# A change to a kernel

A Trainium2 kernel in Tile. Each change is traced through the code before it is run; then its result is given, and at the end why.

## The inputs

From the reference program:

~~~python
D_MODEL = 1024
BATCH = 1
SEQ = 512
DEPTH = 1
D_MIX = D_MODEL
D_CONV = 512
N_CONV_GROUPS = 8
CONV_WIDTH = 3
N_HEADS = 8
HEAD_DIM = 64
D_ATTN = N_HEADS * HEAD_DIM
D_IN = 3 * D_CONV + 3 * D_ATTN
MOBA_BLOCK = 256
MOBA_TOPK = 3
Q_CHUNK = 64
N_GROUPS = 4
EXPERTS_PER_GROUP = 8
N_EXPERTS = N_GROUPS * EXPERTS_PER_GROUP
TOP_K_INNER = 2
D_EXPERT = 512
DISPATCH_BLOCK = 256
PLE_DIM = 256
LN_EPS = 1e-5
DEEPNORM_ALPHA = (2 * DEPTH) ** 0.25
DEEPNORM_BETA = (8 * DEPTH) ** -0.25
kernel_name = "hymba_conv_moba_hmoe_deepnorm"
_drawn_inputs = setup_inputs
def setup_inputs(seed: int = 0) -> dict:
    key = jax.random.key(seed)
    ks = jax.random.split(key, 20)
    f32 = jnp.float32
    nrm = lambda k, shape, sc: jax.random.normal(k, shape, f32) * sc
    L = DEPTH
    return {
        "x": nrm(ks[0], (BATCH, SEQ, D_MODEL), 1.0),
        "p": nrm(ks[1], (DEPTH, BATCH, SEQ, PLE_DIM), 1.0),
        "w_in": nrm(ks[2], (L, D_MODEL, D_IN), D_MODEL ** -0.5),
        "w_conv": nrm(ks[3], (L, CONV_WIDTH, D_CONV), CONV_WIDTH ** -0.5),
        "w_out": nrm(ks[4], (L, D_MIX, D_MODEL), D_MIX ** -0.5 * DEEPNORM_BETA),
        "ln1_g": 1.0 + nrm(ks[5], (L, D_MODEL), 0.02),
        "ln1_b": nrm(ks[6], (L, D_MODEL), 0.02),
        "w_router_g": nrm(ks[7], (L, D_MODEL, N_GROUPS), D_MODEL ** -0.5),
        "b_router_g": nrm(ks[8], (L, N_GROUPS), 0.01),
        "w_router_e": nrm(ks[9], (L, D_MODEL, N_EXPERTS), D_MODEL ** -0.5),
        "b_router_e": nrm(ks[10], (L, N_EXPERTS), 0.01),
        "w_gate": nrm(ks[11], (L, N_EXPERTS, D_MODEL, D_EXPERT), D_MODEL ** -0.5),
        "w_up": nrm(ks[12], (L, N_EXPERTS, D_MODEL, D_EXPERT), D_MODEL ** -0.5),
        "w_down": nrm(ks[13], (L, N_EXPERTS, D_EXPERT, D_MODEL), D_EXPERT ** -0.5 * DEEPNORM_BETA),
        "w_ple_gate": nrm(ks[14], (L, D_MODEL, D_MODEL), D_MODEL ** -0.5),
        "w_ple_proj": nrm(ks[15], (L, PLE_DIM, D_MODEL), PLE_DIM ** -0.5 * DEEPNORM_BETA),
        "ln2_g": 1.0 + nrm(ks[16], (L, D_MODEL), 0.02),
        "ln2_b": nrm(ks[17], (L, D_MODEL), 0.02),
    }
def setup_inputs(seed=0):
    import zlib
    import numpy as np
    out = dict(_drawn_inputs(seed))
    spreads = {}
    factors = {'b_router_g': 21.743, 'b_router_e': 8.0, 'ln2_g': 8.181, 'ln2_b': 8.22}
    for name, (base, spread) in spreads.items():
        noise = np.random.default_rng([zlib.crc32(name.encode()), seed]).standard_normal(out[name].shape)
        drawn = base * np.exp(spread * noise) if base else spread * noise
        out[name] = __import__('jax').numpy.asarray(drawn.astype(out[name].dtype))
    for name, factor in factors.items():
        out[name] = (out[name] * factor).astype(out[name].dtype)
    return out
~~~

## The kernel

This version passes the check below. Parts that the changes do not touch are left out, as marked.

~~~python
from collections import deque
from contextlib import ExitStack
import concourse.bass as bass
import concourse.tile as tile
from concourse import mybir
from concourse._compat import with_exitstack
F32 = mybir.dt.float32
F32R = mybir.dt.float32r
BF16 = mybir.dt.bfloat16
I32 = mybir.dt.int32
U32 = mybir.dt.uint32
AF = mybir.ActivationFunctionType
ALU = mybir.AluOpType
AX = mybir.AxisListType
P = 128
T = 512
NT = T // P
D = 1024
KD = D // P
NH = 8
HD = 64
NE = 32
EPG = 8
FE = 512
CAP = 64
NBLK = T // CAP
GE = 4
NG = NE // GE
NP = NE // 2
ALPHA = 2.0 ** 0.25
EPS = 1e-5
NEG = -1.0e30
SEL = 1024.0
N_SLOTS = 22
PLE_EARLY, PLE_TO = 3, 14
C_ID = 0
C_TRI = C_ID + P
C_MASK = C_TRI + P
C_IOTA = C_MASK + P
C_EIOTA = C_IOTA + CAP
C_SMOD = C_EIOTA + NE
C_KEY = C_SMOD + 1
C_KE = C_KEY + (NBLK - 1) * NE
C_KO = C_KE + (NBLK - 1) * NE
C_END = C_KO + (NBLK - 1) * NE
class Big:
    def __init__(self, s, t):
        self.s, self.t = s, t
def quarter(t, i):
    return t[:, i * 512:(i + 1) * 512]
class Slots:
    def __init__(self, pool, n):
        self.pool, self.q, self.n = pool, deque(range(n)), 0
    def take(self, shape, dtype=F32):
        s = self.q.popleft()
        self.n += 1
        return Big(s, self.pool.tile(list(shape), dtype, tag=f"u{s}", name=f"big{self.n}"))
    def give(self, *bigs):
        for b in bigs:
            self.q.append(b.s)
    def left(self):
        return len(self.q)
@with_exitstack
def hybrid_moe_layer_kernel(ctx: ExitStack, tc: tile.TileContext, xT, xtok, pT, w_in, w_conv, w_out, ln1, w_r,
# ... lines 65 to 67 left out
    cpool = ctx.enter_context(tc.tile_pool(name="cpool", bufs=1))
    upool = ctx.enter_context(tc.tile_pool(name="upool", bufs=1))
    spool = ctx.enter_context(tc.tile_pool(name="spool", bufs=2))
    psum = ctx.enter_context(tc.tile_pool(name="psum", bufs=1, space=bass.MemoryType.PSUM))
    slots = Slots(upool, N_SLOTS)
    banks = {"mm": 2, "s": 3, "y": 2, "z": 1}
    def ps(tag):
        return psum.tile([P, 512], F32, tag=tag, name=f"ps_{tag}", bufs=banks[tag])
    def sm(name, shape, dtype=F32, bufs=2):
        return spool.tile(list(shape), dtype, tag=name, name=name, bufs=bufs)
    def split(hi, lo, raw):
        nc.scalar.copy(hi, raw)
        nc.vector.tensor_sub(lo, raw, hi.bitcast(F32))
    def mm3(o, ah, al, bh, bl, first, last):
        nc.tensor.matmul(o, ah, bh, start=first, stop=False)
        nc.tensor.matmul(o, ah, bl, start=False, stop=False)
        nc.tensor.matmul(o, al, bh, start=False, stop=last)
    queue = deque()
    loaded = {}
    def pump(reserve, ahead=99):
        while queue and slots.left() > reserve and len(loaded) < ahead:
            key, src, shape = queue.popleft()
            b = slots.take(shape)
            t = b.t
            nc.sync.dma_start(t, src)
            loaded[key] = b
    def need(key):
        while key not in loaded:
            pump(slots.left() - 1)
        return loaded.pop(key)
    cs = cpool.tile([P, C_END], F32, name="cs")
    wconv = cpool.tile([P, 4, 3], F32, name="wconv")
    wr = cpool.tile([P, KD, 36], F32, name="wr")
    br = cpool.tile([36, 1], F32, name="br")
    ident = cs[:, C_ID:C_ID + P]
    iota = cs[:, C_IOTA:C_IOTA + CAP]
    eiota = cs[:, C_EIOTA:C_EIOTA + NE]
    smod = cs[:, C_SMOD:C_SMOD + 1]
    identb = cpool.tile([P, P], BF16, name="identb")
    trib = cpool.tile([P, P], BF16, name="trib")
    maskb = cpool.tile([P, P], BF16, name="maskb")
    onesb = cpool.tile([P, P], BF16, name="onesb")
    lnc = cpool.tile([P, 2], F32, name="lnc")
    nc.gpsimd.memset(onesb, 1.0)
    nc.gpsimd.memset(lnc[:, 0:1], EPS)
    nc.gpsimd.memset(lnc[:, 1:2], -0.5)
    order = [6, 8, 10, 7, 9, 11, 0, 2, 4, 1, 3, 5]
    xr = [slots.take([P, 4, T]) for _ in range(2)]
    w0 = slots.take([P, KD, 256])
    first = [(0, 1), (1, 2), (2, 4), (4, 6), (6, 8)]
    for k, e in first:
        nc.sync.dma_start(xr[k // 4].t[:, k % 4:k % 4 + e - k], xT[:, k:e])
        nc.sync.dma_start(w0.t[:, k:e], w_in[order[0]][:, k:e])
    for c in order[1:]:
        queue.append((("w", c), w_in[c], [P, KD, 256]))
    pump(0, 2)
    nc.sync.dma_start(cs, cst)
    nc.sync.dma_start(wconv, w_conv)
    nc.sync.dma_start(wr, w_r)
    nc.sync.dma_start(br, b_r)
    for j in (2, 3):
        queue.append((("wo", j), w_out[j], [P, 2, D]))
    for j in range(2):
        queue.append((("x", j), xtok[j], [P, 2, D]))
# ... lines 132 to 164 left out
    att = {}
    ybank = {}
    def head_tiles(half):
        u = [slots.take([P, 4 * T], F32R) for _ in range(3)]
        for h in range(4):
            heads[4 * half + h] = [quarter(u[i].t, h) for i in range(3)]
        heads[("u", half)] = u
    def put_q(hp, o):
        for h in range(2):
            r, z = slice(64 * h, 64 * h + 64), slice(64 - 64 * h, 128 - 64 * h)
            q = heads[2 * hp + h][0]
            nc.scalar.activation(q[r], o[r], AF.Copy, scale=HD ** -0.5)
            nc.vector.scalar_tensor_tensor(q[z], o[r], HD ** -0.5, q[r].bitcast(F32), op0=ALU.mult, op1=ALU.subtract)
    def put_k(hp, o):
        for h in range(2):
            r, z = slice(64 * h, 64 * h + 64), slice(64 - 64 * h, 128 - 64 * h)
            _, kh, kl = heads[2 * hp + h]
            nc.scalar.copy(kh[r], o[r])
            nc.scalar.copy(kh[z], o[r])
            nc.vector.tensor_sub(kl[r], o[r], kh[r].bitcast(F32))
            nc.vector.tensor_sub(kl[z], o[r], kh[r].bitcast(F32))
    def att_scores(n):
        hp, i = divmod(n, 4)
        ks, kn = (i + 1) * P, max(i + 1, 2) * P
        s = [ps("s") for _ in range(2)]
        for h in range(2):
            q, kh, kl = heads[2 * hp + h]
            nc.tensor.matmul(s[h][:, 0:kn], q[:, i * P:ks], kh[:, 0:kn], start=True, stop=False)
            nc.tensor.matmul(s[h][:, 0:kn], q[:, i * P:ks], kl[:, 0:kn], start=False, stop=False)
            nc.tensor.matmul(s[h][:, i * P:ks], identb, maskb, start=False, stop=True)
        nm, den, rden = sm("nm", [P, 2]), sm("den", [P, 2]), sm("rden", [P, 2])
        buf = slots.take([P, 4 * T])
        pr = [quarter(buf.t, h) for h in range(2)]
        for h in range(2):
            nc.vector.tensor_reduce(nm[:, h:h + 1], s[h][:, 0:ks], axis=AX.X, op=ALU.max, negate=True)
            nc.scalar.activation(pr[h][:, 0:ks], s[h][:, 0:ks], AF.Exp, bias=nm[:, h:h + 1],
                                 accum_out=den[:, h:h + 1])
        nc.vector.reciprocal(rden, den)
        for h in range(2):
            nc.gpsimd.tensor_scalar(pr[h][:, 0:ks], pr[h][:, 0:ks], rden[:, h:h + 1], None, op0=ALU.mult)
        att[n] = buf
    def att_turn(n):
        i = n % 4
        buf = att[n]
        for h in range(2):
            pr, pt = quarter(buf.t, h), quarter(buf.t, 2 + h)
            t = ps("y")
            for j in range(i + 1):
                nc.tensor.transpose(t[:, j * P:(j + 1) * P], pr[:, j * P:(j + 1) * P], ident)
            (nc.scalar.copy if h else nc.vector.tensor_copy)(pt[:, 0:(i + 1) * P], t[:, 0:(i + 1) * P])
    def att_values(n):
        hp, i = divmod(n, 4)
        buf = att.pop(n)
        pts = [quarter(buf.t, 2 + h) for h in range(2)]
        if i == 0:
            ybank[hp] = ps("z")
        y = ybank[hp]
        for j in range(i + 1):
            for h in range(2):
                c = (2 * hp + h) * HD
                nc.tensor.matmul(y[64 * h:64 * h + 64, i * P:(i + 1) * P], vt.t[:, j, c:c + HD],
                                 pts[h][:, j * P:(j + 1) * P], start=(j == 0), stop=(j == i))
        slots.give(buf)
        if i == 3 and hp % 2:
            slots.give(*heads[("u", hp // 2)])
        if i == 3:
            nc.scalar.copy(yah.t[:, hp], y)
            nc.vector.tensor_sub(yal.t[:, hp], y, yah.t[:, hp].bitcast(F32))
    pos = [0, 0, 0]
    def att_step(limit):
        a, b, c = pos
        if a < limit:
            att_scores(a)
            pos[0] += 1
        if b < a:
            att_turn(b)
            pos[1] += 1
        if c < b:
            att_values(c)
            pos[2] += 1
    ych = ycl = None
    held = {}
    done_units = 0
    def conv(m):
        bc, hps = held[m // 2], held.pop(("h", m))
        b, c = quarter(bc.t, m % 2), quarter(bc.t, 2 + m % 2)
        ub = held["u"].t
        u = ub[:, (m % 2) * 1024:(m % 2) * 1024 + T + 2]
        nc.gpsimd.memset(u[:, 0:2], 0.0)
        nc.vector.tensor_mul(u[:, 2:2 + T], c, hps)
        nc.vector.tensor_scalar(c, u[:, 0:T], wconv[:, m, 0:1], None, op0=ALU.mult)
        nc.vector.scalar_tensor_tensor(c, u[:, 1:1 + T], wconv[:, m, 1:2], c, op0=ALU.mult, op1=ALU.add)
        nc.vector.scalar_tensor_tensor(c, u[:, 2:2 + T], wconv[:, m, 2:3], c, op0=ALU.mult, op1=ALU.add)
# ... lines 258 to 262 left out
    woh, wol = {}, {}
    def load_wo(j):
        raw = need(("wo", j))
        woh[j], wol[j] = slots.take([P, 2, D], F32R), slots.take([P, 2, D], F32R)
        split(woh[j].t, wol[j].t, raw.t)
        slots.give(raw)
    def ready_chunk(ci):
        raw = need(("w", order[ci]))
        h, l = slots.take([P, KD, 256], F32R), slots.take([P, KD, 256], F32R)
        split(h.t, l.t, raw.t)
        slots.give(raw)
        ready[ci] = (h, l)
# ... lines 275 to 291 left out
            pair = [ps("mm") for _ in range(2)]
# ... lines 293 to 301 left out
                o = ps("mm")
# ... lines 303 to 315 left out
                o = ps("mm")
# ... lines 317 to 335 left out
    def project(tt, half, yh, yl, js):
        o = ps("mm")
        ts, cs_ = slice(tt * P, (tt + 1) * P), slice(half * 512, (half + 1) * 512)
        for k in range(4):
            j, r = js[k // 2], k % 2
            mm3(o, yh.t[:, k, ts], yl.t[:, k, ts], woh[j].t[:, r, cs_], wol[j].t[:, r, cs_], k == 0, k == 3)
        return o
    xres = [need(("x", j)) for j in range(2)]
    def row(tt, half=None):
        t = xres[tt // 2].t[:, tt % 2]
        return t if half is None else t[:, half * 512:(half + 1) * 512]
    for tt in range(NT):
# ... lines 348 to 355 left out
    def norm(t, st, g, b):
        mv, rs = sm("mv", [P, 2]), sm("rs", [P, 1])
        nc.vector.bn_aggr(mv, st)
        nc.gpsimd.tensor_tensor(rs, mv[:, 1:2], lnc[:, 0:1], op=ALU.add)
        nc.gpsimd.tensor_tensor(rs, rs, lnc[:, 1:2], op=ALU.pow)
        nc.vector.scalar_tensor_tensor(t, t, mv[:, 0:1], g, op0=ALU.subtract, op1=ALU.mult)
        nc.vector.scalar_tensor_tensor(t, t, rs, b, op0=ALU.mult, op1=ALU.add)
    x1h = [slots.take([P, 2, D], F32R) for _ in range(2)]
    x1l = [slots.take([P, 2, D], F32R) for _ in range(2)]
    x1T = [slots.take([P, KD, 2 * P]) for _ in range(2)]
    ln1t = need(("ln1",))
    rm = cpool.tile([P, NT, NE], F32, name="rm")
    rmb = cpool.tile([P, NT, NE], BF16, name="rmb")
    mb = cpool.tile([P, NT, NE], BF16, name="mb")
    wtok = cpool.tile([P, NT, NE], F32, name="wtok")
    def mix_row(tt):
        st = sm("st", [P, 2, 6])
        for half in range(2):
            o = project(tt, half, ych, ycl, (0, 1))
            r = row(tt, half)
            nc.vector.tensor_add(r, r, o)
            nc.vector.bn_stats(st[:, half], r)
        norm(row(tt), st, ln1t.t[:, 0:D], ln1t.t[:, D:2 * D])
    def turn_row(tt):
        t = row(tt)
        for q in range(2):
            o = ps("y")
            for k in range(4):
                c = 4 * q + k
                nc.tensor.transpose(o[:, k * P:(k + 1) * P], t[:, c * P:(c + 1) * P], ident)
            nc.scalar.copy(x1T[tt // 2].t[:, 4 * q:4 * q + 4, (tt % 2) * P:(tt % 2 + 1) * P],
                           o.rearrange("p (k n) -> p k n", k=4))
        h, l = x1h[tt // 2].t[:, tt % 2], x1l[tt // 2].t[:, tt % 2]
        nc.scalar.copy(h, t)
        (nc.vector if tt == NT - 1 else nc.gpsimd).tensor_sub(l, t, h.bitcast(F32))
    def scale_row(tt):
        nc.scalar.activation(row(tt), row(tt), AF.Copy, scale=ALPHA)
    def logits(tt):
        o = ps("z")
        for k in range(KD):
            nc.tensor.matmul(o[0:36, 0:P], wr[:, k], x1T[tt // 2].t[:, k, (tt % 2) * P:(tt % 2 + 1) * P],
                             start=(k == 0), stop=(k == KD - 1))
        lt = sm("lt", [36, P])
        nc.scalar.activation(lt, o[0:36, 0:P], AF.Identity, bias=br)
        o = ps("s")
        nc.tensor.transpose(o[:, 0:36], lt, ident[0:36, 0:36])
        return o
    def route(tt, o):
        lg, le = sm("lg", [P, 8]), sm("le", [P, 4, EPG])
        nc.gpsimd.memset(lg[:, 4:8], NEG)
        nc.vector.tensor_copy(lg[:, 0:4], o[:, 0:4])
        m8, i8, gf = sm("m8", [P, 8]), sm("i8", [P, 8], U32), sm("gf", [P, 1])
        nc.vector.max(m8, lg)
        nc.vector.max_index(i8, m8, lg)
        nm, eg, sg = sm("nmg", [P, 1]), sm("eg", [P, 4]), sm("sg", [P, 1])
        nc.vector.tensor_scalar(nm, m8[:, 0:1], -1.0, None, op0=ALU.mult)
        nc.scalar.activation(eg, lg[:, 0:4], AF.Exp, bias=nm, accum_out=sg)
        nc.vector.tensor_copy(gf, i8[:, 0:1])
        g4 = sm("g4", [P, 4])
        nc.vector.tensor_scalar(g4, eiota[:, 0:4], gf, None, op0=ALU.is_equal)
        nc.vector.tensor_mul(le, o[:, 4:36].rearrange("p (g e) -> p g e", g=4), g4[:, :, None].to_broadcast([P, 4, EPG]))
        l8 = sm("l8", [P, EPG])
        nc.vector.tensor_reduce(l8, le.rearrange("p g e -> p e g"), axis=AX.X, op=ALU.add)
        n8, j8, jf = sm("n8", [P, 8]), sm("j8", [P, 8], U32), sm("jf", [P, 2])
        nc.vector.max(n8, l8)
        nc.vector.max_index(j8, n8, l8)
        dl, tw, w2 = sm("dl", [P, 1]), sm("tw", [P, 1]), sm("w2", [P, 2])
        nc.vector.tensor_sub(dl, n8[:, 1:2], n8[:, 0:1])
        nc.scalar.activation(tw, dl, AF.Exp)
        nc.vector.tensor_copy(jf, j8[:, 0:2])
        nc.vector.scalar_tensor_tensor(jf, gf.to_broadcast([P, 2]), float(EPG), jf, op0=ALU.mult, op1=ALU.add)
        m1 = sm("m1", [P, NE])
        nc.vector.tensor_scalar(m1, eiota, jf[:, 0:1], None, op0=ALU.is_equal)
        nc.vector.scalar_tensor_tensor(mb[:, tt], eiota, jf[:, 1:2], m1, op0=ALU.is_equal, op1=ALU.add)
        dn = sm("dn", [P, 1])
        nc.vector.scalar_tensor_tensor(dn, tw, 1.0, sg, op0=ALU.add, op1=ALU.mult)
        nc.vector.reciprocal(w2[:, 0:1], dn)
        nc.vector.tensor_mul(w2[:, 1:2], w2[:, 0:1], tw)
        w1t = sm("w1t", [P, NE])
        nc.vector.tensor_scalar(m1, m1, w2[:, 0:1], None, op0=ALU.mult)
        nc.vector.tensor_scalar(w1t, eiota, jf[:, 1:2], w2[:, 1:2], op0=ALU.is_equal, op1=ALU.mult)
        nc.vector.tensor_add(wtok[:, tt], m1, w1t)
    def rank(tt):
        r = ps("s")
        nc.tensor.matmul(r[:, 0:NE], trib, mb[:, tt], start=True, stop=(tt == 0))
        for t2 in range(tt):
            nc.tensor.matmul(r[:, 0:NE], onesb, mb[:, t2], start=False, stop=(t2 == tt - 1))
        nc.vector.scalar_tensor_tensor(rm[:, tt], mb[:, tt], SEL, r[:, 0:NE], op0=ALU.mult, op1=ALU.add)
        nc.vector.tensor_scalar(rmb[:, tt], rm[:, tt], -SEL, None, op0=ALU.add)
    ple = {}
    def ple_task(n):
        c, tt = divmod(n, NT)
        if n == 0:
            ple["pt"], ple["pp"] = need(("pt",)), need(("pp",))
        if tt == 0:
            ple["pg"] = need(("pg", c))
        cc = slice(c * 256, (c + 1) * 256)
        o = ps("s")
        for k in range(KD):
            nc.tensor.matmul(o[:, 0:256], x1T[tt // 2].t[:, k, (tt % 2) * P:(tt % 2 + 1) * P], ple["pg"].t[:, k],
                             start=(k == 0), stop=(k == KD - 1))
            if k % 2:
                yield 0.9
        for k in range(2):
            nc.tensor.matmul(o[:, 256:512], ple["pt"].t[:, k, tt * P:(tt + 1) * P], ple["pp"].t[:, k, cc],
                             start=(k == 0), stop=(k == 1))
        if tt == 3:
            slots.give(ple["pg"])
            if c == 3:
                slots.give(ple["pt"], ple["pp"], *x1T)
        s = sm("ps", [P, 256])
        nc.scalar.activation(s, o[:, 0:256], AF.Sigmoid)
        nc.vector.tensor_mul(s, s, o[:, 256:512])
        r = row(tt)[:, cc]
        nc.gpsimd.tensor_tensor(r, r, s, op=ALU.add)
        yield 0.9
    def ple_run(t):
        for _ in ple_task(t):
            pass
    mix_row(0)
    mix_row(1)
    turn_row(0)
    lg0 = logits(0)
    mix_row(2)
    route(0, lg0)
    scale_row(0)
    turn_row(1)
    lg1 = logits(1)
    mix_row(3)
    slots.give(ych, ycl, ln1t, *(w[j] for j in (0, 1) for w in (woh, wol)))
    route(1, lg1)
    scale_row(1)
    turn_row(2)
    lg2 = logits(2)
    rank(0)
    rank(1)
    ple_run(0)
    route(2, lg2)
    scale_row(2)
    turn_row(3)
    ple_run(1)
    lg3 = logits(3)
    rank(2)
    route(3, lg3)
    scale_row(3)
    ple_run(2)
    rank(3)
    pump(4)
    cnt = ps("z")
    for tt in range(NT):
        nc.tensor.matmul(cnt[:, 0:NE], onesb, mb[:, tt], start=(tt == 0), stop=(tt == NT - 1))
    keys = cpool.tile([P, NBLK - 1, NE], F32, name="keys")
    for b in range(1, NBLK):
        nc.vector.tensor_scalar(keys[:, b - 1], cnt[:, 0:NE], float(CAP * b), None, op0=ALU.is_gt)
    nx, nxi = sm("nx", [P, 1]), cpool.tile([P, 1], I32, name="nxi")
    nc.vector.tensor_reduce(nx, keys, axis=AX.XY, op=ALU.add)
    nc.vector.tensor_copy(nxi, nx)
    def gather_piece(xe, pt, k, n):
        o = ps("s")
        for i, (tt, src) in enumerate((tt, s) for tt in range(NT) for s in (x1h, x1l)):
            nc.tensor.matmul(o[:, 0:n], src[tt // 2].t[:, tt % 2, k * P:(k + 1) * P], pt[:, tt],
                             start=(i == 0), stop=(i == 2 * NT - 1))
        (nc.scalar.copy if k % 2 else nc.vector.tensor_copy)(xe[:, k], o[:, 0:n])
    def slot_weights(ws, sel, wcol, n):
        o = ps("z")
        for tt in range(NT):
            nc.tensor.matmul(o[0:n * CAP, 0:n], sel(tt).bitcast(F32), wcol(tt), start=(tt == 0), stop=(tt == NT - 1))
        for i in range(n):
            r = slice(i * CAP, (i + 1) * CAP)
            nc.vector.tensor_copy(ws[r, 0:1], o[r, i:i + 1])
    def place(t, cols, n):
        o = ps("s")
        m = n * CAP
        for tt in range(NT):
            for i in range(n):
                nc.tensor.matmul(o[i * CAP:(i + 1) * CAP, tt * P:(tt + 1) * P],
                                 cols(tt)[:, i:i + 1].to_broadcast([P, CAP]), identb, start=True, stop=True)
        nc.vector.tensor_scalar(t[0:m], o[0:m], smod[0:m], None, op0=ALU.is_equal)
    def gate_up(o, k, xs, ws):
        for a in range(2):
            for i, (x, w) in enumerate(zip(xs, ws)):
                nc.tensor.matmul(o[a][i * CAP:(i + 1) * CAP], x, w[:, a * FE:(a + 1) * FE],
                                 start=(k == 0), stop=(k == KD - 1))
    def swiglu(s, h, o, ws, n):
        m = n * CAP
        nc.scalar.activation(s[0:m, 0:FE], o[0][0:m], AF.Sigmoid)
        nc.vector.tensor_mul(s[0:m, 0:FE], s[0:m, 0:FE], o[0][0:m])
        nc.vector.scalar_tensor_tensor(h[0:m, 0:FE], s[0:m, 0:FE], ws[0:m, 0:1], o[1][0:m], op0=ALU.mult, op1=ALU.mult)
    def turn_hidden(h, n):
        m = n * CAP
        o = ps("z")
        for f in range(4):
            nc.tensor.transpose(o[:, f * m:(f + 1) * m], h[0:m, f * P:(f + 1) * P], ident[0:m, 0:m])
        ht = sm("ht", [P, 4, P])
        nc.scalar.copy(ht[:, :, 0:m], o[:, 0:4 * m].rearrange("p (f n) -> p f n", f=4))
        return ht
    def down(o, f, ht, ws):
        for h in range(2):
            for i, w in enumerate(ws):
                r = slice(i * CAP, (i + 1) * CAP)
                nc.tensor.matmul(o[h][r], ht[:, f, r], w[:, h * 512:(h + 1) * 512], start=(f == 0), stop=(f == 3))
    def split_out(y, o, n):
        m = n * CAP
        for h in range(2):
            yh, yl = quarter(y, 2 * h), quarter(y, 2 * h + 1)
            nc.scalar.copy(yh[0:m], o[h][0:m])
            nc.vector.tensor_sub(yl[0:m], o[h][0:m], yh[0:m].bitcast(F32))
    def scatter(tt, h, pt, y, n):
        m = n * CAP
        o = ps("s")
        for i in range(2):
            nc.tensor.matmul(o, pt[0:m, tt * P:(tt + 1) * P], quarter(y, 2 * h + i)[0:m], start=(i == 0), stop=(i == 1))
        r = row(tt, h)
        nc.vector.tensor_add(r, r, o)
    pts, xe, wsl = {}, {}, {}
    def select(g):
        xe[g] = slots.take([P, KD, GE, CAP])
        wsl[g] = [sm("wsl", [P, 1], bufs=6) for _ in range(2)]
        if g % 2 == 0:
            pts[g // 2] = slots.take([P, NT, 2 * GE, CAP], F32R)
        b = pts[g // 2]
        hs = slice((g % 2) * GE, (g % 2 + 1) * GE)
        for tt in range(NT):
            nc.vector.tensor_tensor(b.t[:, tt, hs], iota[:, None, :].to_broadcast([P, GE, CAP]),
                                    rm[:, tt, g * GE:(g + 1) * GE, None].to_broadcast([P, GE, CAP]), op=ALU.is_equal)
    def gather_group(g):
        b = pts[g // 2]
        hs = (g % 2) * GE
        for k in range(KD):
            gather_piece(xe[g].t.rearrange("p k e s -> p k (e s)"),
                         b.t[:, :, hs:hs + GE].rearrange("p t e s -> p t (e s)"), k, GE * CAP)
            if k % 4 == 3:
                q = k // 4
                r, c = hs + 2 * q, g * GE + 2 * q
                slot_weights(wsl[g][q], lambda tt: b.t[:, tt, r:r + 2].rearrange("p e s -> p (e s)"),
                             lambda tt: wtok[:, tt, c:c + 2], 2)
            if k == KD - 1 and g % 2:
                slots.give(pts.pop(g // 2))
            yield 0.9
    def overflow():
        nv = nc.values_load(nxi[0:1, 0:1], min_val=0, max_val=2 * T // CAP - 1)
        with tc.If(nv > 0):
            kv = cs[:, C_KEY:C_KEY + (NBLK - 1) * NE].rearrange("p (b e) -> p b e", e=NE)
            ke = cs[:, C_KE:C_KE + (NBLK - 1) * NE].rearrange("p (b e) -> p b e", e=NE)
            ko = cs[:, C_KO:C_KO + (NBLK - 1) * NE].rearrange("p (b e) -> p b e", e=NE)
            nc.vector.tensor_mul(keys, keys, kv)
            own = list(slots.q)
            ws, xeb, wb, yb, tb = own[0:2], own[2], own[3], own[4], own[5]
            with tc.For_i(0, nv) as _:
                tab = upool.tile([P, 4 * T], F32, tag=f"u{tb}", name="tab")
                top = sm("top", [P, 1])
                hv = quarter(tab, 0)[:, 0:(NBLK - 1) * NE].rearrange("p (b e) -> p b e", e=NE)
                tv = quarter(tab, 1)[:, 0:(NBLK - 1) * NE].rearrange("p (b e) -> p b e", e=NE)
                nc.vector.tensor_reduce(top, keys, axis=AX.XY, op=ALU.max)
                nc.vector.tensor_scalar(hv, keys, top, None, op0=ALU.is_equal)
                ef, of, ei = sm("ef", [P, 1]), sm("of", [P, 1]), sm("ei", [P, 1], I32)
                nc.vector.tensor_mul(tv, hv, ke)
                nc.vector.tensor_reduce(ef, tv, axis=AX.XY, op=ALU.add)
                nc.vector.tensor_mul(tv, hv, ko)
                nc.vector.tensor_reduce(of, tv, axis=AX.XY, op=ALU.add)
                nc.vector.tensor_mul(tv, hv, keys)
                nc.vector.tensor_sub(keys, keys, tv)
                nc.vector.tensor_copy(ei, ef)
                pi = sm("pi", [P, 2], I32)
                nc.vector.tensor_scalar(pi[:, 1:2], ei, 1, None, op0=ALU.bitwise_and)
                nc.vector.tensor_scalar(pi[:, 0:1], ei, 1, None, op0=ALU.logical_shift_right)
                pv = nc.values_load(pi[0:1, 0:1], min_val=0, max_val=NP - 1)
                sv = nc.values_load(pi[0:1, 1:2], min_val=0, max_val=1)
                one, io = sm("one", [P, NE]), sm("io", [P, CAP])
                nc.vector.tensor_scalar(one, eiota, ef, None, op0=ALU.is_equal)
                nc.vector.tensor_scalar(io, iota, of, None, op0=ALU.add)
                tm, rc, wc, rcb = sm("tm", [P, NT, NE]), sm("rc", [P, NT]), sm("wc", [P, NT]), sm("rcb", [P, NT], BF16)
                bone = one[:, None, :].to_broadcast([P, NT, NE])
                nc.vector.tensor_mul(tm, rm, bone)
                nc.vector.tensor_reduce(rc, tm, axis=AX.X, op=ALU.add)
                nc.vector.tensor_mul(tm, wtok, bone)
                nc.vector.tensor_reduce(wc, tm, axis=AX.X, op=ALU.add)
                nc.vector.tensor_scalar(rcb, rc, of, -SEL, op0=ALU.subtract, op1=ALU.add)
                work = upool.tile([P, 4 * T], F32R, tag=f"u{wb}", name="work")
                se = quarter(work, 0)[:, 0:NT * CAP].rearrange("p (t s) -> p t s", t=NT)
                nc.vector.tensor_tensor(se, io[:, None, :].to_broadcast([P, NT, CAP]),
                                        rc[:, :, None].to_broadcast([P, NT, CAP]), op=ALU.is_equal)
                xo = upool.tile([P, KD, CAP], F32, tag=f"u{xeb}", name="xo")
                for k in range(KD):
                    gather_piece(xo, se, k, CAP)
                wso = sm("wso", [P, 1])
                slot_weights(wso, lambda tt: se[:, tt], lambda tt: wc[:, tt:tt + 1], 1)
                pt = quarter(work, 1)
                place(pt, lambda tt: rcb[:, tt:tt + 1], 1)
                o = [ps("mm") for _ in range(2)]
                for u in range(4):
                    t = upool.tile([P, 2, D], F32, tag=f"u{ws[u % 2]}", name="wo")
                    for r in range(2):
                        nc.sync.dma_start(t[:, r], w_e[bass.ds(pv, 1), 2 * u + r, :, bass.ds(sv, 1)].rearrange("o p a d -> p (o a d)"))
                    for r in range(2):
                        gate_up(o, 2 * u + r, [xo[:, 2 * u + r]], [t[:, r]])
                h = quarter(tab, 3)
                swiglu(quarter(tab, 2), h, o, wso, 1)
                ht = turn_hidden(h, 1)
                o = [ps("y") for _ in range(2)]
                for u in range(2):
                    t = upool.tile([P, 2, D], F32, tag=f"u{ws[u % 2]}", name="wo")
                    for r in range(2):
                        nc.sync.dma_start(t[:, r], w_e[bass.ds(pv, 1), 8 + 2 * u + r, :, bass.ds(sv, 1)].rearrange("o p a d -> p (o a d)"))
                    for r in range(2):
                        down(o, 2 * u + r, ht, [t[:, r]])
                y = upool.tile([P, 4 * T], F32R, tag=f"u{yb}", name="yo")
                split_out(y, o, 1)
                for tt in range(NT):
                    for half in range(2):
                        scatter(tt, half, pt, y, 1)
    select(0)
    for _ in gather_group(0):
        pass
    fills, spare = deque(), [0.0]
    def fill(cost):
        spare[0] += cost
        while fills and spare[0] > 0:
            try:
                spare[0] -= next(fills[0])
            except StopIteration:
                fills.popleft()
        spare[0] = min(spare[0], 1.0)
    def place_pair(n, t):
        place(t, lambda tt: rmb[:, tt, 2 * n:2 * n + 2], 2)
        yield 0.3
    def scatter_pair(pt, y, *bufs):
        for tt in range(NT):
            for h in range(2):
                scatter(tt, h, pt, y, 2)
                if (tt, h) == (NT - 1, 1):
                    slots.give(*bufs)
                yield 0.45
    scat = None
    for n in range(NP):
        g, r = divmod(n, 2)
        reserve = 2
        o = [ps("mm") for _ in range(2)]
        if r == 0 and g + 1 < NG:
            select(g + 1)
            fills.append(gather_group(g + 1))
        fills.extend(ple_task(t) for t in tasks.get(n, []))
        pt = sm("pt", [P, T], F32R)
        if scat is not None:
            fills.insert(1, scat)
        fills.insert(1, place_pair(n, pt))
        for k in range(KD):
            b = need(("e", n, k))
            gate_up(o, k, [xe[g].t[:, k, 2 * r + i] for i in range(2)], [b.t[:, i] for i in range(2)])
            slots.give(b)
            pump(reserve)
            fill(0.9)
        s, h = sm("sw", [P, FE], bufs=1), sm("hw", [P, FE], bufs=1)
        swiglu(s, h, o, wsl[g][r], 2)
        fill(2.2)
        ht = turn_hidden(h, 2)
        fill(0.9)
        o = [ps("y") for _ in range(2)]
        for f in range(4):
            b = need(("e", n, 8 + f))
            down(o, f, ht, [b.t[:, i] for i in range(2)])
            slots.give(b)
            pump(reserve)
            if f < 3:
                fill(0.9)
        y = slots.take([P, 4 * T], F32R)
        split_out(y.t, o, 2)
        scat = scatter_pair(pt, y.t, y)
        if r == 1:
            while fills:
                fill(9.0)
            slots.give(xe.pop(g))
    for _ in scat:
        pass
    ln2t = need(("ln2",))
    overflow()
    for tt in range(NT):
        t = row(tt)
        st = sm("st", [P, 2, 6])
        for h in range(2):
            nc.vector.bn_stats(st[:, h], row(tt, h))
# ... lines 737 to 753 left out
    def rows(m):
        return m.reshape(m.shape[0] // P, P, *m.shape[1:]).swapaxes(0, 1)
# ... lines 756 to 777 left out
def kernel(**inputs):
# ... lines 779 to 785 left out
    for name, a in _layout(_np, inputs).items():
        a = _np.ascontiguousarray(a)
        arrays[f"in_{name}_dram"] = a
        args.append(nc.dram_tensor(f"in_{name}_dram", a.shape, _mybir.dt.from_np(a.dtype), kind="ExternalInput").ap())
    o = nc.dram_tensor("out_0_dram", (T, D), F32, kind="ExternalOutput").ap()
# ... lines 791 to 795 left out
~~~

## The check

Each version is built for the chip and then run in the instruction-level simulator with its race detector on. The run must end, and the outputs must be finite and agree with the reference within bounds. A version can fail by a data race, a semaphore race, a deadlock, NaN or inf, wrong values, a read of memory that it has not written, or a refusal by the build. The simulator fills memory that was never written with NaN and refuses most reads of bytes that still belong to an earlier tile. Tile gives a tile its slot at its first write; tiles of one tag take their slots in the order in which the code first writes them, while other ready work may be reordered; a deadlock over slots is found when the kernel is built.

## Change 1, to the kernel above

~~~diff
--- before.py
+++ after.py
@@ -31,7 +31,7 @@
 EPS = 1e-5
 NEG = -1.0e30
 SEL = 1024.0
-N_SLOTS = 22
+N_SLOTS = 23
 PLE_EARLY, PLE_TO = 3, 14
 C_ID = 0
 C_TRI = C_ID + P
@@ -183,6 +183,8 @@
             nc.scalar.copy(kh[z], o[r])
             nc.vector.tensor_sub(kl[r], o[r], kh[r].bitcast(F32))
             nc.vector.tensor_sub(kl[z], o[r], kh[r].bitcast(F32))
+    def att_bufs(n):
+        return [quarter(att[n].t, 2 * (n % 2) + h) for h in range(2)]
     def att_scores(n):
         hp, i = divmod(n, 4)
         ks, kn = (i + 1) * P, max(i + 1, 2) * P
@@ -193,8 +195,9 @@
             nc.tensor.matmul(s[h][:, 0:kn], q[:, i * P:ks], kl[:, 0:kn], start=False, stop=False)
             nc.tensor.matmul(s[h][:, i * P:ks], identb, maskb, start=False, stop=True)
         nm, den, rden = sm("nm", [P, 2]), sm("den", [P, 2]), sm("rden", [P, 2])
-        buf = slots.take([P, 4 * T])
-        pr = [quarter(buf.t, h) for h in range(2)]
+        if n % 2 == 0:
+            att[n] = att[n + 1] = slots.take([P, 4 * T])
+        pr = att_bufs(n)
         for h in range(2):
             nc.vector.tensor_reduce(nm[:, h:h + 1], s[h][:, 0:ks], axis=AX.X, op=ALU.max, negate=True)
             nc.scalar.activation(pr[h][:, 0:ks], s[h][:, 0:ks], AF.Exp, bias=nm[:, h:h + 1],
@@ -202,20 +205,16 @@
         nc.vector.reciprocal(rden, den)
         for h in range(2):
             nc.gpsimd.tensor_scalar(pr[h][:, 0:ks], pr[h][:, 0:ks], rden[:, h:h + 1], None, op0=ALU.mult)
-        att[n] = buf
     def att_turn(n):
         i = n % 4
-        buf = att[n]
-        for h in range(2):
-            pr, pt = quarter(buf.t, h), quarter(buf.t, 2 + h)
+        for h, p in enumerate(att_bufs(n)):
             t = ps("y")
             for j in range(i + 1):
-                nc.tensor.transpose(t[:, j * P:(j + 1) * P], pr[:, j * P:(j + 1) * P], ident)
-            (nc.scalar.copy if h else nc.vector.tensor_copy)(pt[:, 0:(i + 1) * P], t[:, 0:(i + 1) * P])
+                nc.tensor.transpose(t[:, j * P:(j + 1) * P], p[:, j * P:(j + 1) * P], ident)
+            (nc.scalar.copy if h else nc.vector.tensor_copy)(p[:, 0:(i + 1) * P], t[:, 0:(i + 1) * P])
     def att_values(n):
         hp, i = divmod(n, 4)
-        buf = att.pop(n)
-        pts = [quarter(buf.t, 2 + h) for h in range(2)]
+        pts = att_bufs(n)
         if i == 0:
             ybank[hp] = ps("z")
         y = ybank[hp]
@@ -224,7 +223,8 @@
                 c = (2 * hp + h) * HD
                 nc.tensor.matmul(y[64 * h:64 * h + 64, i * P:(i + 1) * P], vt.t[:, j, c:c + HD],
                                  pts[h][:, j * P:(j + 1) * P], start=(j == 0), stop=(j == i))
-        slots.give(buf)
+        if n % 2:
+            slots.give(att[n])
         if i == 3 and hp % 2:
             slots.give(*heads[("u", hp // 2)])
         if i == 3:
@@ -236,7 +236,7 @@
         if a < limit:
             att_scores(a)
             pos[0] += 1
-        if b < a:
+        if b < a - 1 or a == limit and b < a:
             att_turn(b)
             pos[1] += 1
         if c < b:
@@ -395,7 +395,7 @@
         for k in range(KD):
             nc.tensor.matmul(o[0:36, 0:P], wr[:, k], x1T[tt // 2].t[:, k, (tt % 2) * P:(tt % 2 + 1) * P],
                              start=(k == 0), stop=(k == KD - 1))
-        lt = sm("lt", [36, P])
+        lt = sm("lt", [36, P], bufs=1)
         nc.scalar.activation(lt, o[0:36, 0:P], AF.Identity, bias=br)
         o = ps("s")
         nc.tensor.transpose(o[:, 0:36], lt, ident[0:36, 0:36])
@@ -463,7 +463,7 @@
             slots.give(ple["pg"])
             if c == 3:
                 slots.give(ple["pt"], ple["pp"], *x1T)
-        s = sm("ps", [P, 256])
+        s = sm("ps", [P, 256], bufs=3)
         nc.scalar.activation(s, o[:, 0:256], AF.Sigmoid)
         nc.vector.tensor_mul(s, s, o[:, 256:512])
         r = row(tt)[:, cc]
@@ -472,44 +472,6 @@
     def ple_run(t):
         for _ in ple_task(t):
             pass
-    mix_row(0)
-    mix_row(1)
-    turn_row(0)
-    lg0 = logits(0)
-    mix_row(2)
-    route(0, lg0)
-    scale_row(0)
-    turn_row(1)
-    lg1 = logits(1)
-    mix_row(3)
-    slots.give(ych, ycl, ln1t, *(w[j] for j in (0, 1) for w in (woh, wol)))
-    route(1, lg1)
-    scale_row(1)
-    turn_row(2)
-    lg2 = logits(2)
-    rank(0)
-    rank(1)
-    ple_run(0)
-    route(2, lg2)
-    scale_row(2)
-    turn_row(3)
-    ple_run(1)
-    lg3 = logits(3)
-    rank(2)
-    route(3, lg3)
-    scale_row(3)
-    ple_run(2)
-    rank(3)
-    pump(4)
-    cnt = ps("z")
-    for tt in range(NT):
-        nc.tensor.matmul(cnt[:, 0:NE], onesb, mb[:, tt], start=(tt == 0), stop=(tt == NT - 1))
-    keys = cpool.tile([P, NBLK - 1, NE], F32, name="keys")
-    for b in range(1, NBLK):
-        nc.vector.tensor_scalar(keys[:, b - 1], cnt[:, 0:NE], float(CAP * b), None, op0=ALU.is_gt)
-    nx, nxi = sm("nx", [P, 1]), cpool.tile([P, 1], I32, name="nxi")
-    nc.vector.tensor_reduce(nx, keys, axis=AX.XY, op=ALU.add)
-    nc.vector.tensor_copy(nxi, nx)
     def gather_piece(xe, pt, k, n):
         o = ps("s")
         for i, (tt, src) in enumerate((tt, s) for tt in range(NT) for s in (x1h, x1l)):
@@ -523,6 +485,82 @@
         for i in range(n):
             r = slice(i * CAP, (i + 1) * CAP)
             nc.vector.tensor_copy(ws[r, 0:1], o[r, i:i + 1])
+    pts, xe, wsl = {}, {}, {}
+    def select(g, tts=range(NT)):
+        if tts[0] == 0:
+            xe[g] = slots.take([P, KD, GE, CAP])
+            wsl[g] = [sm("wsl", [P, 1], bufs=6) for _ in range(2)]
+            if g % 2 == 0:
+                pts[g // 2] = slots.take([P, NT, 2 * GE, CAP], F32R)
+        b = pts[g // 2]
+        hs = slice((g % 2) * GE, (g % 2 + 1) * GE)
+        for tt in tts:
+            nc.vector.tensor_tensor(b.t[:, tt, hs], iota[:, None, :].to_broadcast([P, GE, CAP]),
+                                    rm[:, tt, g * GE:(g + 1) * GE, None].to_broadcast([P, GE, CAP]), op=ALU.is_equal)
+    def group_weights(g, q):
+        b = pts[g // 2]
+        r, c = (g % 2) * GE + 2 * q, g * GE + 2 * q
+        slot_weights(wsl[g][q], lambda tt: b.t[:, tt, r:r + 2].rearrange("p e s -> p (e s)"),
+                     lambda tt: wtok[:, tt, c:c + 2], 2)
+    def gather_first(tts, banks4=None):
+        n = GE * CAP
+        o = banks4 or [ps("mm") for _ in range(2)] + [ps("y") for _ in range(2)]
+        for k in range(KD):
+            d = o[k // 2][:, (k % 2) * n:(k % 2 + 1) * n]
+            for tt in tts:
+                pt = pts[0].t[:, tt, 0:GE].rearrange("p e s -> p (e s)")
+                for s in (x1h, x1l):
+                    nc.tensor.matmul(d, s[tt // 2].t[:, tt % 2, k * P:(k + 1) * P], pt,
+                                     start=(tt == 0 and s is x1h), stop=(tt == NT - 1 and s is x1l))
+            if tts[-1] == NT - 1:
+                (nc.scalar.copy if k % 2 else nc.vector.tensor_copy)(xe[0].t[:, k].rearrange("p e s -> p (e s)"), d)
+        if banks4:
+            group_weights(0, 0)
+            group_weights(0, 1)
+        return o
+    def gather_group(g):
+        b = pts[g // 2]
+        hs = (g % 2) * GE
+        for k in range(KD):
+            gather_piece(xe[g].t.rearrange("p k e s -> p k (e s)"),
+                         b.t[:, :, hs:hs + GE].rearrange("p t e s -> p t (e s)"), k, GE * CAP)
+            if k % 4 == 3:
+                group_weights(g, k // 4)
+            if k == KD - 1 and g % 2:
+                slots.give(pts.pop(g // 2))
+            yield 0.9
+    mix_row(0)
+    mix_row(1)
+    turn_row(0)
+    lg0 = logits(0)
+    mix_row(2)
+    route(0, lg0)
+    turn_row(1)
+    lg1 = logits(1)
+    mix_row(3)
+    slots.give(ych, ycl, ln1t, *(w[j] for j in (0, 1) for w in (woh, wol)))
+    route(1, lg1)
+    turn_row(2)
+    lg2 = logits(2)
+    rank(0)
+    rank(1)
+    ple_run(0)
+    route(2, lg2)
+    turn_row(3)
+    ple_run(1)
+    rank(2)
+    lg3 = logits(3)
+    select(0, (0, 1, 2))
+    first = gather_first((0, 1, 2))
+    route(3, lg3)
+    rank(3)
+    select(0, (3,))
+    pump(1)
+    left = ple_task(2)
+    next(left), next(left)
+    gather_first((3,), first)
+    for tt in range(NT):
+        scale_row(tt)
     def place(t, cols, n):
         o = ps("s")
         m = n * CAP
@@ -536,17 +574,17 @@
             for i, (x, w) in enumerate(zip(xs, ws)):
                 nc.tensor.matmul(o[a][i * CAP:(i + 1) * CAP], x, w[:, a * FE:(a + 1) * FE],
                                  start=(k == 0), stop=(k == KD - 1))
-    def swiglu(s, h, o, ws, n):
+    def swiglu(h, o, ws, n):
         m = n * CAP
-        nc.scalar.activation(s[0:m, 0:FE], o[0][0:m], AF.Sigmoid)
-        nc.vector.tensor_mul(s[0:m, 0:FE], s[0:m, 0:FE], o[0][0:m])
-        nc.vector.scalar_tensor_tensor(h[0:m, 0:FE], s[0:m, 0:FE], ws[0:m, 0:1], o[1][0:m], op0=ALU.mult, op1=ALU.mult)
+        nc.scalar.activation(h[0:m], o[0][0:m], AF.Sigmoid)
+        nc.vector.tensor_mul(h[0:m], h[0:m], o[0][0:m])
+        nc.vector.scalar_tensor_tensor(h[0:m], h[0:m], ws[0:m, 0:1], o[1][0:m], op0=ALU.mult, op1=ALU.mult)
     def turn_hidden(h, n):
         m = n * CAP
         o = ps("z")
         for f in range(4):
             nc.tensor.transpose(o[:, f * m:(f + 1) * m], h[0:m, f * P:(f + 1) * P], ident[0:m, 0:m])
-        ht = sm("ht", [P, 4, P])
+        ht = sm("ht", [P, 4, P], bufs=1)
         nc.scalar.copy(ht[:, :, 0:m], o[:, 0:4 * m].rearrange("p (f n) -> p f n", f=4))
         return ht
     def down(o, f, ht, ws):
@@ -567,31 +605,17 @@
             nc.tensor.matmul(o, pt[0:m, tt * P:(tt + 1) * P], quarter(y, 2 * h + i)[0:m], start=(i == 0), stop=(i == 1))
         r = row(tt, h)
         nc.vector.tensor_add(r, r, o)
-    pts, xe, wsl = {}, {}, {}
-    def select(g):
-        xe[g] = slots.take([P, KD, GE, CAP])
-        wsl[g] = [sm("wsl", [P, 1], bufs=6) for _ in range(2)]
-        if g % 2 == 0:
-            pts[g // 2] = slots.take([P, NT, 2 * GE, CAP], F32R)
-        b = pts[g // 2]
-        hs = slice((g % 2) * GE, (g % 2 + 1) * GE)
+    keys = cpool.tile([P, NBLK - 1, NE], F32, name="keys")
+    nxi = cpool.tile([P, 1], I32, name="nxi")
+    def count_blocks():
+        cnt = ps("z")
         for tt in range(NT):
-            nc.vector.tensor_tensor(b.t[:, tt, hs], iota[:, None, :].to_broadcast([P, GE, CAP]),
-                                    rm[:, tt, g * GE:(g + 1) * GE, None].to_broadcast([P, GE, CAP]), op=ALU.is_equal)
-    def gather_group(g):
-        b = pts[g // 2]
-        hs = (g % 2) * GE
-        for k in range(KD):
-            gather_piece(xe[g].t.rearrange("p k e s -> p k (e s)"),
-                         b.t[:, :, hs:hs + GE].rearrange("p t e s -> p t (e s)"), k, GE * CAP)
-            if k % 4 == 3:
-                q = k // 4
-                r, c = hs + 2 * q, g * GE + 2 * q
-                slot_weights(wsl[g][q], lambda tt: b.t[:, tt, r:r + 2].rearrange("p e s -> p (e s)"),
-                             lambda tt: wtok[:, tt, c:c + 2], 2)
-            if k == KD - 1 and g % 2:
-                slots.give(pts.pop(g // 2))
-            yield 0.9
+            nc.tensor.matmul(cnt[:, 0:NE], onesb, mb[:, tt], start=(tt == 0), stop=(tt == NT - 1))
+        for b in range(1, NBLK):
+            nc.vector.tensor_scalar(keys[:, b - 1], cnt[:, 0:NE], float(CAP * b), None, op0=ALU.is_gt)
+        nx = sm("nx", [P, 1])
+        nc.vector.tensor_reduce(nx, keys, axis=AX.XY, op=ALU.add)
+        nc.vector.tensor_copy(nxi, nx)
     def overflow():
         nv = nc.values_load(nxi[0:1, 0:1], min_val=0, max_val=2 * T // CAP - 1)
         with tc.If(nv > 0):
@@ -624,7 +648,8 @@
                 one, io = sm("one", [P, NE]), sm("io", [P, CAP])
                 nc.vector.tensor_scalar(one, eiota, ef, None, op0=ALU.is_equal)
                 nc.vector.tensor_scalar(io, iota, of, None, op0=ALU.add)
-                tm, rc, wc, rcb = sm("tm", [P, NT, NE]), sm("rc", [P, NT]), sm("wc", [P, NT]), sm("rcb", [P, NT], BF16)
+                tm = quarter(tab, 2)[:, 0:NT * NE].rearrange("p (t e) -> p t e", t=NT)
+                rc, wc, rcb = sm("rc", [P, NT]), sm("wc", [P, NT]), sm("rcb", [P, NT], BF16)
                 bone = one[:, None, :].to_broadcast([P, NT, NE])
                 nc.vector.tensor_mul(tm, rm, bone)
                 nc.vector.tensor_reduce(rc, tm, axis=AX.X, op=ALU.add)
@@ -650,7 +675,7 @@
                     for r in range(2):
                         gate_up(o, 2 * u + r, [xo[:, 2 * u + r]], [t[:, r]])
                 h = quarter(tab, 3)
-                swiglu(quarter(tab, 2), h, o, wso, 1)
+                swiglu(h, o, wso, 1)
                 ht = turn_hidden(h, 1)
                 o = [ps("y") for _ in range(2)]
                 for u in range(2):
@@ -664,9 +689,6 @@
                 for tt in range(NT):
                     for half in range(2):
                         scatter(tt, half, pt, y, 1)
-    select(0)
-    for _ in gather_group(0):
-        pass
     fills, spare = deque(), [0.0]
     def fill(cost):
         spare[0] += cost
@@ -689,24 +711,28 @@
     scat = None
     for n in range(NP):
         g, r = divmod(n, 2)
-        reserve = 2
+        reserve = 1 if n == 0 else 2
         o = [ps("mm") for _ in range(2)]
-        if r == 0 and g + 1 < NG:
-            select(g + 1)
-            fills.append(gather_group(g + 1))
+        if n == 2:
+            count_blocks()
+        if n == 0:
+            fills.append(left)
         fills.extend(ple_task(t) for t in tasks.get(n, []))
-        pt = sm("pt", [P, T], F32R)
+        pt = sm("pt", [P, T], F32R, bufs=1)
+        fills.insert(1, place_pair(n, pt))
         if scat is not None:
             fills.insert(1, scat)
-        fills.insert(1, place_pair(n, pt))
         for k in range(KD):
             b = need(("e", n, k))
             gate_up(o, k, [xe[g].t[:, k, 2 * r + i] for i in range(2)], [b.t[:, i] for i in range(2)])
             slots.give(b)
+            if k == 0 and r == 0 and g + 1 < NG:
+                select(g + 1)
+                fills.append(gather_group(g + 1))
             pump(reserve)
             fill(0.9)
-        s, h = sm("sw", [P, FE], bufs=1), sm("hw", [P, FE], bufs=1)
-        swiglu(s, h, o, wsl[g][r], 2)
+        h = sm("hw", [P, FE], bufs=1)
+        swiglu(h, o, wsl[g][r], 2)
         fill(2.2)
         ht = turn_hidden(h, 2)
         fill(0.9)
~~~

### Trace

1. Hunks in order.
 - `N_SLOTS` 22 to 23: one more 8 KiB SBUF slot.
 - `att_bufs`, `att_scores`, `att_turn`, `att_values`: two units share one slot, quarters `2 * (n % 2) + h`; the transposed result overwrites its source; the slot goes back on odd `n`.
 - `att_step`: the turn lags one more step, except at `a == limit`.
 - `lt` to 1 buffer, `ps` to 3; later `ht` and `pt` to 1, `sw` removed, `tm` moved into `tab`.
 - The row sequence moves below the gather helpers; `scale_row` moves to its end; `select` takes a list of token tiles; new `gather_first` uses two `mm` and two `y` banks; `left = ple_task(2)` is started early.
 - `swiglu` works in place in `h`; `count_blocks` moves to `n == 2`; the next group's `select` moves behind `k == 0`; `place_pair` and `scat` swap insertion order.

2. Space. Does the extra slot fit?
 - Slots: 23 * 8192 = 188416 B.
 - `C_END` is 1153 columns, 4612 B. With `wconv`, `wr`, `br`, four bf16 squares, `lnc`, `rm`, `rmb`, `mb`, `wtok`, `keys` and `nxi`, `cpool` is about 9400 B after padding.
 - Large `spool` tags: `lt` 512, `ps` 3072, `pt`, `hw` and `ht` 2048 each, 9728 B in all (16384 before). Small tags are near 3840 B.
 - The sum is about 211400 B against about 208 KiB. The net growth is 8192 - 6656 = 1536 B. Left-out lines may hold further small tags. The sum fits narrowly as printed.

3. Attention. Can a quarter be overwritten too early?
 - `att[n] = att[n + 1] = slots.take(...)` runs at even `n`; unit 0 uses quarters 0 and 1, unit 1 quarters 2 and 3.
 - In `att_turn`, every transpose reads `p` into the bank `t` before the copy writes `p`. Tile orders that write behind the reads, and the copy depends on `t`.
 - Columns written are `0:ks`, with `ks = (i + 1) * P`, exactly those transposed and then read by `att_values`.
 - Lag: scores 0 at step 0, turn 0 at step 2, values 0 at step 3, values 1 at step 4. Pairs taken at steps 0, 2 and 4 make three live slots, as many as the old three single units.
 - The give at odd `n` follows the second unit's matmuls in code. At the limit, `a == limit and b < a` drains the last unit. The draining loop itself is left out. No fault here.

4. Moved reads before the gather. `select(0, (0, 1, 2))` reads `rm[:, 0:3]`; `rank(0)`, `rank(1)` and `rank(2)` stand above it, and `rank(2)` follows `route(2, lg2)`. `select(0, (3,))` follows `rank(3)`. `x1h` and `x1l` of tile 2 come from `turn_row(2)`, and of tile 3 from `turn_row(3)`. `group_weights` runs only in the second call, when `wtok` of tile 3 exists. Every byte has its writer.

5. `gather_first`, first call, `tts = (0, 1, 2)`, `n = 256`. The destination is `d = o[k // 2][:, (k % 2) * n:(k % 2 + 1) * n]`, so `k = 0` and `k = 1` share one bank, columns 0:256 and 256:512.
 - `k = 0`: six matmuls, the first with `start=(tt == 0 and s is x1h)`. None has `stop`, since that needs `tt == 3`. The group stays open.
 - `k = 1`: its first matmul again has `start=True`, into the same bank, all 128 partitions.
 - The question is whether that second start harms the open first group. The Trainium skill's PSUM page states that a `first_mm` matmul clears the written bits of the whole 2 KiB bank on the quadrants it writes, not just its own columns, and leaves the data. After it, columns 0:256 hold the sum over tiles 0 to 2 with clear bits.
 - Second call, `tts = (3,)`: for `k = 0` the first matmul (`x1h`, tile 3) has `start=False`. The bits are clear, so it overwrites. The `x1l` matmul then adds. The sum over tiles 0 to 2 is gone.
 - For `k = 1` the bits were set by its own matmuls and nothing cleared them later, so it accumulates properly.
 - The same holds for pairs (2,3), (4,5) and (6,7). `xe[0]` at `k` = 0, 2, 4, 6 holds only tokens 384 to 511; selected tokens of the first three tiles contribute zero there.
 - The old `gather_piece` took a fresh bank per `k` and closed its group before another began.
 - The values are finite: every column had been written. By that page `gate_up` for `n = 0` and `n = 1` (four experts of group 0) therefore sees half of the features as zero for most tokens. By that page this follows on every schedule, because the two starts and the late matmuls are on one engine in program order.

6. Scaling. Does `scale_row` still precede everything added to the row? The old order was `scale_row(0)`, then `ple_run(0)`. Now `ple_run(0)` and `ple_run(1)` run first; each ends in `nc.gpsimd.tensor_tensor(r, r, s, op=ALU.add)` on `row(0)[:, 0:256]` and `row(1)[:, 0:256]`. Only afterwards does `for tt in range(NT): scale_row(tt)` multiply all 1024 columns by 1.189. The gated term in those columns becomes 1.189 times too large. Task 2 is safe: two `next` calls stop inside its matmul loop, after `k = 3`, before its add. This is a second error of value: the term's size is roughly 0.3, so about 0.06 of error goes into the last norm, whose gain is drawn eightfold.

7. PSUM held across the two calls. Between them stand `route(3, lg3)`, `rank(3)`, `select` and two pieces of `ple_task(2)`; they use `s` only. `turn_row(3)`, which needs `y`, is above. `s` has three banks: `lg3`, the rank tile, then `left`'s tile. After the second call all four banks are copied out, so the `mm` pair of `n = 0` can be written. No cycle.

8. `pt` with one buffer. The order now matters: `fills.insert(1, place_pair(n, pt))`, then `fills.insert(1, scat)`. With a non-empty queue this gives [x, scat, place]. With an empty one it gives [place, scat], and the new `pt` is written in code before the old one's last reads. The queue is emptied after odd `n`, and `gather_group` is appended only after `k == 0`, so an even `n` without tasks meets this; `tasks` is left out. In that case the write waits for a slot, while the scatter's matmuls and adds need only the two other `s` banks and do not depend on the new tile, so they can go ahead as ready work. A deadlock is possible there but not shown.

9. Slots at `n = 0`: `pump(1)` leaves one free, the give at `k = 0` makes two, `select(1)` takes one (`xe[1]`; `pts[0]` is shared). At `n = 2` three are free and two are taken. `y` takes one reserved slot. No empty take follows from the printed lines.

10. `swiglu` in place: sigmoid into `h`, then two vector operations, each with a single PSUM tensor input; legal. `tm` in quarter 2 of `tab` is clear of `hv`, `tv` and `h`. `count_blocks` writes `nxi` and `keys` at `n == 2`, long before `overflow()`.

11. Weighing. By the PSUM page, the cleared written bits of step 5 destroy half of the features of most tokens in the input of four experts on every schedule; the late scaling of step 6 is also certain but smaller. Both leave finite numbers and break no ordering. A build stop over `pt` (step 8) or over space (step 2) would come earlier but is not shown. The forecast is a run to the end with outputs outside the bounds.

Verdict before the run: it gives wrong values (chance of passing: 4 in 100).

### Result

The version deadlocked.

~~~text
DeadlockException: Deadlock detected!
Tile pt_5100 (needed by I-5116, InstTensorScalarPtr from kernel.py::571) is waiting for a slot of tag 'pt' (without tag= or offset=, a tile's tag is its name) of pool 'spool' (bufs=1); all of that tag's slots are held by pt_4946.
Tile ps_s_5125 (needed by I-5126, InstMatmult from kernel.py::605) is waiting for a slot of tag 's' of pool 'psum' (bufs=3); all of that tag's slots are held by ps_s_5107, ps_s_5117, ps_s_5121.
Tile big302_5165 (needed by I-5166, InstDMACopy from kernel.py::92) is waiting for a slot of tag 'u10' of pool 'upool' (bufs=1); all of that tag's slots are held by big286_4974.
If the tiles on a line above must be live at the same time, raise bufs= for their tag or give some of them another tag.
  line 817, in kernel: with _tile.TileContext(nc) as tc:
~~~

## Why change 1 failed

Another version passed the same check. Against the failing version:

~~~diff
--- before.py
+++ after.py
@@ -108,7 +108,9 @@
     maskb = cpool.tile([P, P], BF16, name="maskb")
     onesb = cpool.tile([P, P], BF16, name="onesb")
     lnc = cpool.tile([P, 2], F32, name="lnc")
+    zerob = cpool.tile([P, P], BF16, name="zerob")
     nc.gpsimd.memset(onesb, 1.0)
+    nc.gpsimd.memset(zerob, 0.0)
     nc.gpsimd.memset(lnc[:, 0:1], EPS)
     nc.gpsimd.memset(lnc[:, 1:2], -0.5)
     order = [6, 8, 10, 7, 9, 11, 0, 2, 4, 1, 3, 5]
@@ -504,16 +506,21 @@
                      lambda tt: wtok[:, tt, c:c + 2], 2)
     def gather_first(tts, banks4=None):
         n = GE * CAP
-        o = banks4 or [ps("mm") for _ in range(2)] + [ps("y") for _ in range(2)]
+        o = banks4
+        if o is None:
+            o = [ps("mm") for _ in range(2)] + [ps("y") for _ in range(2)]
+            for b in o:
+                nc.tensor.matmul(b, zerob, onesb[:, 0:1].to_broadcast([P, 512]), start=True, stop=False)
         for k in range(KD):
             d = o[k // 2][:, (k % 2) * n:(k % 2 + 1) * n]
             for tt in tts:
                 pt = pts[0].t[:, tt, 0:GE].rearrange("p e s -> p (e s)")
                 for s in (x1h, x1l):
                     nc.tensor.matmul(d, s[tt // 2].t[:, tt % 2, k * P:(k + 1) * P], pt,
-                                     start=(tt == 0 and s is x1h), stop=(tt == NT - 1 and s is x1l))
-            if tts[-1] == NT - 1:
-                (nc.scalar.copy if k % 2 else nc.vector.tensor_copy)(xe[0].t[:, k].rearrange("p e s -> p (e s)"), d)
+                                     start=False, stop=(k % 2 == 1 and tt == NT - 1 and s is x1l))
+            if k % 2 and tts[-1] == NT - 1:
+                (nc.scalar.copy if k % 4 == 3 else nc.vector.tensor_copy)(
+                    xe[0].t[:, k - 1:k + 1].rearrange("p k e s -> p (k e s)"), o[k // 2])
         if banks4:
             group_weights(0, 0)
             group_weights(0, 1)
@@ -698,10 +705,13 @@
             except StopIteration:
                 fills.popleft()
         spare[0] = min(spare[0], 1.0)
-    def place_pair(n, t):
+    places = {}
+    def place_pair(n):
+        places[n] = t = sm("pt", [P, T], F32R, bufs=1)
         place(t, lambda tt: rmb[:, tt, 2 * n:2 * n + 2], 2)
         yield 0.3
-    def scatter_pair(pt, y, *bufs):
+    def scatter_pair(n, y, *bufs):
+        pt = places.pop(n)
         for tt in range(NT):
             for h in range(2):
                 scatter(tt, h, pt, y, 2)
@@ -718,10 +728,9 @@
         if n == 0:
             fills.append(left)
         fills.extend(ple_task(t) for t in tasks.get(n, []))
-        pt = sm("pt", [P, T], F32R, bufs=1)
-        fills.insert(1, place_pair(n, pt))
-        if scat is not None:
-            fills.insert(1, scat)
+        head = [fills.popleft()] if fills else []
+        head += [scat] if scat is not None else []
+        fills.extendleft(reversed(head + [place_pair(n)]))
         for k in range(KD):
             b = need(("e", n, k))
             gate_up(o, k, [xe[g].t[:, k, 2 * r + i] for i in range(2)], [b.t[:, i] for i in range(2)])
@@ -746,7 +755,7 @@
                 fill(0.9)
         y = slots.take([P, 4 * T], F32R)
         split_out(y.t, o, 2)
-        scat = scatter_pair(pt, y.t, y)
+        scat = scatter_pair(n, y.t, y)
         if r == 1:
             while fills:
                 fill(9.0)
~~~

The queue order is at fault. With `fills` empty, `fills.insert(1, place_pair(n, pt))` followed by `fills.insert(1, scat)` gives [place, scat], and the change also cut `pt` to `bufs=1`.

The ids show that order. `ps_s_5107` is followed by the eight matmuls of `place`, then I-5116, its `tensor_scalar` into `pt_5100`. `ps_s_5117` and `ps_s_5121` begin two scatters, and `ps_s_5125` a third. I-5116 needs the slot of `pt_4946`, which is free only after the last scatter has read it. The scatters need `s` banks: one holds `place`'s result until I-5116, and two wait for their `tensor_add`.

The message does not name why those adds stand still. Likely they are queued on Vector behind I-5116. The `u10` line is likely a consequence: readers of `big286_4974` stuck behind I-5126.

The message shows the new tile waiting for the slot that the old one holds; Tile releases that slot only after every access to the old tile.

The `head` list puts `scat` before `place_pair(n)` even when the queue is empty, which cures the cycle. The move of `sm("pt", ...)` into `place_pair` and `places.pop(n)` follow that order. In the first kernel `scat` was inserted first, so `place_pair` landed in front of it only behind another fill, and `pt` had two buffers.

On a chip. The build stops while the instructions are being ordered, so no program exists and nothing reaches a chip.

The trace in hindsight. Step 8 reached the right lines and dropped them: the scatters "can go ahead as ready work". It assumed that the `tensor_add` of `scatter` would pass the blocked `tensor_scalar` of `place`, though both are on Vector, whose written order this kernel fixes with `tc.manual_schedule()`. Counting three `s` banks, one held by `place`, against eight scatters showed the danger. Its limit to an even `n` is also too narrow: an odd `n` with a drained queue qualifies. Six ids between `pt_5100` and `ps_s_5107` leave no room for `select`'s four vector operations, so likely an odd `n` or `n == 14`.

Step 5's lost sums are supported by the Trainium skill's PSUM page (not run in this version). The passing version removes that fault: one zero matmul starts each whole bank, and all later ones use `start=False`.

Step 6's late `scale_row` remains untouched in the passing version. The pass shows that it does not break the bounds, so it was no ground for the forecast.

To carry over. When a tag drops to one buffer, write out the queue order for the empty queue as well, and check that the old tile's last reader comes before the new tile's first write. Count the banks both need and the engine they share before trusting reordering to break the wait.
